# A change to a kernel

A Trainium2 kernel in Tile for eight cores. Each change is traced through the code before it is run; then its result is given, and at the end why.

## The inputs

From the reference program:

~~~python
D_MODEL = 1024
BATCH = 1
SEQ = 1024
DEPTH = 2
N_MIXERS = 2
N_A_LAYERS = (DEPTH + 1) // 2
N_B_LAYERS = DEPTH // 2
CHUNK = 128
GATE_WIDTH = D_MODEL
GATE_GROUPS = 8
GATE_GROUP_DIM = GATE_WIDTH // GATE_GROUPS
WINDOW_DILATIONS = ((128, 1), (512, 4), (2048, 16))
N_DIL_GROUPS = len(WINDOW_DILATIONS)
ATT_HEADS = 8
HEAD_DIM = 64
ATT_WIDTH = ATT_HEADS * HEAD_DIM
N_BUCKETS = 32
MAX_EXACT = N_BUCKETS // 2
REL_MAX_DISTANCE = max(w for w, _ in WINDOW_DILATIONS)
D_FF = 4 * D_MODEL
EPS = 1e-6
NEG_INF = -1e30
kernel_name = "interleaved_gmlp_dilated_attention_trunk"
_drawn_inputs = setup_float32
def setup_float32(seed: int = 0) -> dict:
    key = jax.random.key(0)
    ks = jax.random.split(key, 16)
    f32 = jnp.float32
    nrm = lambda k, shape, s: jax.random.normal(k, shape, f32) * s
    qkv_cols = 3 * N_DIL_GROUPS * ATT_HEADS * HEAD_DIM
    return {
        "x": jax.random.normal(ks[0], (BATCH, SEQ, D_MODEL), f32),
        "mix_norm_g": 1.0 + nrm(ks[1], (DEPTH, D_MODEL), 0.05),
        "mlp_norm_g": 1.0 + nrm(ks[2], (DEPTH, D_MODEL), 0.05),
        "final_norm_g": 1.0 + nrm(ks[3], (D_MODEL,), 0.05),
        "a_w_in": nrm(ks[4], (N_A_LAYERS, D_MODEL, 2 * GATE_WIDTH), D_MODEL ** -0.5),
        "a_ln_g": 1.0 + nrm(ks[5], (N_A_LAYERS, GATE_WIDTH), 0.05),
        "a_ln_b": nrm(ks[6], (N_A_LAYERS, GATE_WIDTH), 0.02),
        "a_w_s": nrm(ks[7], (N_A_LAYERS, GATE_GROUPS, CHUNK, CHUNK), CHUNK ** -0.5),
        "a_b_s": 1.0 + nrm(ks[8], (N_A_LAYERS, GATE_GROUPS, CHUNK), 0.1),
        "a_w_out": nrm(ks[9], (N_A_LAYERS, GATE_WIDTH, D_MODEL), GATE_WIDTH ** -0.5),
        "b_w_qkv": nrm(ks[10], (N_B_LAYERS, D_MODEL, qkv_cols), D_MODEL ** -0.5),
        "b_w_out": nrm(ks[11], (N_B_LAYERS, ATT_WIDTH, D_MODEL), ATT_WIDTH ** -0.5),
        "rel_bias": nrm(ks[12], (N_BUCKETS, N_DIL_GROUPS * ATT_HEADS), 0.5),
        "w_up": nrm(ks[13], (DEPTH, D_MODEL, D_FF), D_MODEL ** -0.5),
        "w_down": nrm(ks[14], (DEPTH, D_FF, D_MODEL), D_FF ** -0.5),
    }
def setup_float32(seed=0):
    import zlib
    import numpy as np
    out = dict(_drawn_inputs(seed))
    spreads = {}
    factors = {'a_ln_g': 2.7, 'a_ln_b': 6.621}
    for name, (base, spread) in spreads.items():
        noise = np.random.default_rng([zlib.crc32(name.encode()), seed]).standard_normal(out[name].shape)
        drawn = base * np.exp(spread * noise) if base else spread * noise
        out[name] = __import__('jax').numpy.asarray(drawn.astype(out[name].dtype))
    for name, factor in factors.items():
        out[name] = (out[name] * factor).astype(out[name].dtype)
    return out
def setup_inputs():
    return {k: jnp.asarray(v).astype(jnp.bfloat16) for k, v in setup_float32(0).items()}
~~~

## The kernel

This version passes the check below.

~~~python
import contextlib
import math
import ml_dtypes
import numpy as np
from concourse import bass, mybir
from concourse.libnrt import PhysicalAddress
from concourse.kernels.custom_comms.operand import DstId, remote_transfer
BF = mybir.dt.bfloat16
F32 = mybir.dt.float32
I32 = mybir.dt.int32
ACTF = mybir.ActivationFunctionType
ALU = mybir.AluOpType
AX = mybir.AxisListType
POOL = mybir.EngineType.Pool
GROUP = [list(range(8))]
D = 1024
EPS = 1e-6
NEG = -1e30
L0 = L1 = L2 = 383
def input_shard_spec():
    pair = ("core_a", "core_b")
    return {
        "x": (None, pair, None),
        "a_ln_g": (None, "hbm"),
        "a_ln_b": (None, "hbm"),
        "a_w_s": (None, "hbm", None, None),
        "a_b_s": (None, "hbm", None),
        "a_w_out": (None, "hbm", None),
        "w_up": (None, None, "hbm"),
        "w_down": (None, "hbm", None),
    }
def _bucket(dist):
    dist = np.asarray(dist)
    nf = np.maximum(dist, 1).astype(np.float32)
    large = 16 + (np.log(nf / 16) / math.log(2048 / 16) * 16).astype(np.int32)
    return np.where(dist < 16, dist, np.minimum(large, 31))
def _consts():
    c = np.zeros((128, 4, 128), np.float32)
    c[:, 0] = np.eye(128)
    for r in range(4):
        for k in range(32):
            t = 4 * k + r
            p = 32 * r + k
            c[127 - t, 1, p] = 1.0
            c[32 * r + 31 - k, 2, p] = 1.0
            c[p, 3, : t + 1] = 1.0
    n = L0 + L1 + L2
    hot = np.zeros((32, n), np.float32)
    neg = np.full((1, n), NEG, np.float32)
    def put(col, dist):
        hot[int(_bucket(np.array([dist]))[0]), col] = 1.0
        neg[0, col] = 0.0
    for i in range(L0):
        if 0 <= 255 - i <= 128:
            put(i, 255 - i)
    for i in range(L1):
        d = 255 - i
        if 0 <= d <= 128:
            put(L0 + i, 4 * d)
        if d >= 0 and d % 4 == 0:
            put(L0 + L1 + i, 4 * d)
    b = ml_dtypes.bfloat16
    return c.reshape(128, 512).astype(b), hot.astype(b), neg.astype(b)
def kernel(tc, ins, outs):
    nc = tc.nc
    PE, DVE, ACT, SP, GP = nc.tensor, nc.vector, nc.scalar, nc.sync, nc.gpsimd
    cpack, hot, neg = _consts()
    cpack_d = nc.inline_tensor(cpack, name="k_cpack")
    hot_d = nc.inline_tensor(hot, name="k_hot")
    neg_d = nc.inline_tensor(neg, name="k_neg")
    pid = nc.sync.partition_id()
    par = pid % 2
    def dep(later, earlier):
        tc.add_manual_dep(
            later.ins,
            earlier.ins.name,
            mybir.DependencyInfo(mybir.DependencyClass.Sync, mybir.DependencyReason.DATA),
            reason="queue order",
        )
    def after(later, earlier):
        tc.add_manual_dep(
            later.ins,
            earlier.ins.name,
            mybir.DependencyInfo(mybir.DependencyClass.NoSync, mybir.DependencyReason.DATA),
            reason="engine order",
        )
    class InOrder:
        def __init__(self, eng):
            self.eng, self.prev = eng, None
        def __getattr__(self, name):
            call = getattr(self.eng, name)
            def issue(*args, **kw):
                i = call(*args, **kw)
                if self.prev is not None:
                    after(i, self.prev)
                self.prev = i
                return i
            return issue
    with contextlib.ExitStack() as st:
        cp = st.enter_context(tc.sbuf_pool(name="cp", bufs=1))
        wp = st.enter_context(tc.sbuf_pool(name="wp", bufs=20))
        dp = st.enter_context(tc.tile_pool(name="dp", bufs=1, space=bass.MemoryType.DRAM))
        ps = st.enter_context(tc.psum_pool(name="ps", bufs=4))
        pst = contextlib.ExitStack()
        pb_ = [pst.enter_context(tc.psum_pool(name="pac0", bufs=4))]
        cur = [cp]
        def sb(shape, dt, name, tag=None, bufs=None):
            return cur[0].tile(shape, dt, name=name, tag=tag or name, bufs=bufs)
        def keep(shape, dt, name, tag=None, bufs=None):
            return cp.tile(shape, dt, name=name, tag=tag or name, bufs=bufs)
        def mm(shape=(128, 512), dt=F32):
            return ps.tile(list(shape), dt, name="mm", tag="mm", bufs=4)
        def acc():
            return pb_[0].tile([128, 1024], F32, name="acc", tag="acc", bufs=2)
        def acs():
            return [pb_[0].tile([128, 512], F32, name="ac", tag="ac", bufs=4) for _ in range(2)]
        def tr(shape):
            return mm(shape, BF)
        ones = keep([128, 128], BF, "ones")
        DVE.memset(ones[:], 1.0)
        epsc = keep([128, 1], F32, "epsc")
        DVE.memset(epsc[:], EPS)
        zt = keep([128, 512], BF, "zt")
        DVE.memset(zt[:], 0.0)
        def fill(n):
            for _ in range(n):
                PE.matmul(mm()[:], zt[:, 0:128], zt[:], start=True, stop=True)
        warm = keep([128, 1], F32, "warm")
        ACT.activation(warm[:], epsc[:], ACTF.Sqrt)
        fill(10)
        hO, rO, gO = ([keep([128, 512], F32, f"hO{f}") for f in range(2)], [keep([128, 1], F32, f"rO{f}") for f in range(2)], [keep([128, 512], BF, f"gO{f}") for f in range(2)])
        for f in range(2):
            for z in (hO[f], rO[f], gO[f]):
                GP.memset(z[:], 0.0)
        stA = contextlib.ExitStack()
        cur[0] = stA.enter_context(tc.sbuf_pool(name="pa", bufs=1))
        cpk = keep([128, 4, 128], BF, "cpk")
        ACT.dma_start(out=cpk[:], in_=cpack_d[:, :].rearrange("p (a f) -> p a f", a=4))
        ident, permA, permB, tril = (cpk[:, i, :] for i in range(4))
        gn = sb([32, 128], BF, "gn")
        ACT.dma_start(out=gn[0:16], in_=ins["mix_norm_g"].rearrange("l (kt p) -> (l kt) p", p=128))
        ACT.dma_start(out=gn[16:32], in_=ins["mlp_norm_g"].rearrange("l (kt p) -> (l kt) p", p=128))
        x16 = [sb([128, D], BF, f"x16_{s}") for s in range(2)]
        xv = ins["x"][0].rearrange("(c kk r) d -> c r kk d", c=2, r=4)
        for s in range(2):
            c = par if s == 0 else 1 - par
            SP.dma_start(out=x16[s][:], in_=xv[bass.ds(c, 1)])
        stream = []
        def piece(out, in_, depth=3):
            d = SP.dma_start(out=out, in_=in_)
            stream.append(d)
            if depth and len(stream) > depth:
                dep(d, stream[-1 - depth])
            return d
        def chunk(t, src, depth=3):
            n = t.shape[1] // 2
            a = piece(t[:, 0:n], src[:, 0:n], depth)
            piece(t[:, n : 2 * n], src[:, n : 2 * n], depth)
            return a
        wuv = ins["a_w_in"][0].rearrange("(kt p) f -> p kt f", p=128)
        wv = [wp.tile([128, 4, 512], BF, name="w", tag="w") for _ in range(2)]
        wu = [wp.tile([128, 4, 512], BF, name="w", tag="w") for _ in range(2)]
        for i in range(2):
            SP.dma_start(out=wv[i][:], in_=wuv[:, 4 * i : 4 * i + 4, bass.ds(par * 512 + 1024, 512)])
        for i in range(2):
            SP.dma_start(out=wu[i][:], in_=wuv[:, 4 * i : 4 * i + 4, bass.ds(par * 512, 512)])
        def bcast(t, row, n, eng):
            eng.dma_start(out=t[:], in_=bass.AP(row.tensor, row.offset, [[0, 128], [1, n]]))
        wsn = sb([128, 4, 128], BF, "wsn")
        wsv = ins["a_w_s"][0].rearrange("g (kk r) s -> r kk g s", r=4)
        for r in range(4):
            SP.dma_start(out=wsn[32 * r : 32 * r + 32], in_=wsv[r])
        bsr = sb([128, 4, 128], BF, "bsr")
        GP.memset(bsr[:], 0.0)
        SP.dma_start(out=bsr[0:1], in_=ins["a_b_s"][:, :, :])
        lng = sb([128, 512], BF, "lng")
        lnb = sb([128, 512], BF, "lnb")
        bcast(lng, ins["a_ln_g"][0], 512, SP)
        bcast(lnb, ins["a_ln_b"][0], 512, SP)
        wo_d = ins["a_w_out"][0].rearrange("(ct p) n -> p ct n", p=128)
        wo = [wp.tile([128, 2, 1024], BF, name="w", tag="w") for _ in range(2)]
        hold_wo = [chunk(wo[i], wo_d[:, 2 * i : 2 * i + 2, :]) for i in range(2)][1]
        def load_up(layer, depth=3):
            up_d = ins["w_up"][layer].rearrange("(kt p) f -> p kt f", p=128)
            up = [wp.tile([128, 8, 256], BF, name="w", tag="w") for _ in range(8)]
            parts = [chunk(up[c], up_d[:, :, 256 * c : 256 * c + 256], depth) for c in range(8)]
            return up, parts
        def load_dn(layer, depth=3):
            dn_d = ins["w_down"][layer].rearrange("(m p) n -> p m n", p=128)
            dn = [wp.tile([128, 2, 1024], BF, name="w", tag="w") for _ in range(8)]
            parts = [chunk(dn[c], dn_d[:, 2 * c : 2 * c + 2, :], depth) for c in range(8)]
            return dn, parts
        up0, parts = load_up(0)
        hold_up0 = parts[3]
        hots = keep([32, L0 + L1 + L2], BF, "hots")
        negs = keep([1, L0 + L1 + L2], BF, "negs")
        rel = keep([32, 3], BF, "rel")
        SP.dma_start(out=hots[:], in_=hot_d[:, :])
        SP.dma_start(out=negs[:], in_=neg_d[:, :])
        SP.dma_start(out=rel[:], in_=ins["rel_bias"].rearrange("b (g h) -> b g h", h=8)[:, :, bass.ds(pid, 1)].rearrange("b g h -> b (g h)"), allow_slow_non_contiguous=True)
        dn0, parts = load_dn(0)
        fdn0 = parts[0]
        uid = [0]
        junk = keep([128, D], BF, "junk")
        def small(n=1, name="sm"):
            uid[0] += 1
            return keep([128, n], F32, f"{name}{uid[0]}")
        def sumsq(src, p0, p1, out):
            n = src.shape[-1]
            ACT.activation(junk[p0:p1, 0:n], src, ACTF.Square, scale=1.0 / 32.0, accum_out=out)
        def rstd_act(ms, p0, p1):
            r = small()
            ACT.activation(r[p0:p1], ms, ACTF.Sqrt, bias=epsc[p0:p1])
            DVE.reciprocal(r[p0:p1], r[p0:p1])
            return r
        def rstd_dve(cols, dve=DVE):
            n = len(cols)
            a, x, t = small(n), small(n), small(n)
            for i, m in enumerate(cols):
                dve.tensor_scalar(a[:, i : i + 1], m, EPS, 256.0, ALU.add, ALU.mult)
            for i in range(n):
                dve.tensor_scalar(x[:, i : i + 1].bitcast(I32), a[:, i : i + 1].bitcast(I32), -0.5, 0x5F3759DF, ALU.mult, ALU.add)
            for c in (3.0, 12.0):
                for i in range(n):
                    X, T = x[:, i : i + 1], t[:, i : i + 1]
                    dve.scalar_tensor_tensor(T, X, a[:, i : i + 1], X, ALU.mult, ALU.mult)
                for i in range(n):
                    X, T = x[:, i : i + 1], t[:, i : i + 1]
                    dve.scalar_tensor_tensor(X, T, c, X, ALU.subtract, ALU.mult)
            return x
        def pair_move(cc, sem, moves):
            for arm in tc.SwitchCoreId([POOL], n=128):
                pd = PhysicalAddress.from_phys(int(arm) ^ 1)
                to = DstId(rid=arm.pa.rid, pnc=pd.pnc)
                w = 16 // len(moves)
                cc.remote_dma_fused(
                    [
                        remote_transfer(
                            dst_ids=[to],
                            dma_engine_mask=((1 << w) - 1) << (w * i),
                            remote_sem=sem.sem,
                            src=s,
                            dst=d,
                        )
                        for i, (s, d) in enumerate(moves)
                    ]
                )
        def pair_send(moves):
            dsts = [d for _, d in moves]
            with tc.collective(replica_groups=GROUP, shared_outs=dsts, sems=1, alternate_barrier_sems=True) as cc:
                pair_move(cc, cc.sems[0], moves)
                return cc.wait_inc(cc.sems[0], 16, acquire=dsts)
        def pair_send2(moves):
            dsts = [d for _, d in moves]
            with tc.collective(replica_groups=GROUP, shared_outs=dsts, sems=len(moves), alternate_barrier_sems=True) as cc:
                for i, m in enumerate(moves):
                    pair_move(cc, cc.sems[i], [m])
                return [cc.wait_inc(cc.sems[i], 16, acquire=[d]) for i, d in enumerate(dsts)]
        def chip_send(dst, src, **kw):
            with tc.collective(replica_groups=GROUP, shared_outs=[dst], sems=1, alternate_barrier_sems=True) as cc:
                inc = cc.remote_dma_broadcast_einops(dst, src, remote_sem=cc.sems[0], **kw)
                return cc.wait_inc(cc.sems[0], inc, acquire=[dst])
        gT = keep([128, 32], F32, "gT")
        t = tr([128, 32])
        PE.transpose(t[:], gn[:], ident[0:32, 0:32])
        DVE.tensor_copy(gT[:], t[:])
        def gcol(which, half=None):
            c0 = 8 * which + (4 * half if half is not None else 0)
            n = 4 if half is not None else 8
            return gT[:, c0 : c0 + n].unsqueeze(2).broadcast_to([128, n, 128])
        def to_feat(src, which, half, dst):
            t = tr([128, 4, 128])
            for k in range(4):
                kt = 4 * half + k
                PE.transpose(t[:, k, :], src[:, 128 * kt : 128 * kt + 128], ident)
            return DVE.tensor_tensor(dst, t[:], gcol(which, half), ALU.mult)
        yta = sb([128, 2, 8, 128], BF, "yta")
        stats = sb([128, 4, 6], F32, "stats")
        vg = [sb([128, 512], BF, f"vg{s}") for s in range(2)]
        ra = []
        for s in range(2):
            ss = small()
            sumsq(x16[s][:], 0, 128, ss[:])
            ra.append(rstd_act(ss[:], 0, 128))
        ys_ = [keep([128, D], BF, f"ya{s}", "y", 2) for s in range(2)]
        pv = [mm(), mm()]
        def vproj(s, kts):
            for kt in kts:
                PE.matmul(pv[s][:], yta[:, s, kt, :], wv[kt // 4][:, kt % 4, :], start=kt == 0, stop=kt == 7)
        y = ys_[0]
        DVE.tensor_scalar(y[:], x16[0][:], ra[0][:], None, ALU.mult)
        to_feat(y, 0, 0, yta[:, 0, 0:4])
        t = tr([128, 4, 128])
        for k in range(4):
            PE.transpose(t[:, k, :], y[:, 512 + 128 * k : 640 + 128 * k], ident)
        for k in range(4):
            ACT.mul(yta[:, 0, 4 + k], t[:, k, :], gT[:, 4 + k : 5 + k])
        y = ys_[1]
        DVE.tensor_scalar(y[:], x16[1][:], ra[1][:], None, ALU.mult)
        vproj(0, range(0, 4))
        to_feat(y, 0, 0, yta[:, 1, 0:4])
        vproj(0, range(4, 8))
        lastev = to_feat(y, 0, 1, yta[:, 1, 4:8])
        vproj(1, range(8))
        P, V, A = InOrder(PE), InOrder(DVE), InOrder(ACT)
        for s in range(2):
            A.activation(vg[s][:], pv[s][:], ACTF.Gelu)
            bst = V.bn_stats(stats[:, s, :], vg[s][:])
        pair_send([(stats[:, 0:2], stats[:, 2:4])])
        wsm = sb([128, 4, 128], BF, "wsm")
        for g in range(4):
            w_ = V.tensor_tensor(wsm[:, g, :].rearrange("p (r kk) -> p r kk", r=4), wsn[:, g, :].rearrange("p (kk r) -> p r kk", r=4), tril.rearrange("p (kk r) -> p r kk", r=4), ALU.mult)
        wst = sb([128, 4, 128], BF, "wst")
        ut = sb([128, 4, 2, 128], BF, "ut")
        pu = [mm([128, 2, 2, 128]) for _ in range(2)]
        def uproj(ct):
            first = None
            for kt in range(8):
                last = P.matmul(pu[ct // 2][:, ct % 2], wu[kt // 4][:, kt % 4, 128 * ct : 128 * ct + 128], yta[:, :, kt, :], start=kt == 0, stop=kt == 7)
                first = first or last
            return first, last
        def gate(c2):
            cs = slice(2 * c2, 2 * c2 + 2)
            return A.activation(ut[:, cs], pu[c2][:], ACTF.Gelu)
        uproj(0)
        uproj(1)
        gate(0)
        u2, l2 = uproj(2)
        t = tr([128, 4, 128])
        for g in range(4):
            x_ = P.transpose(t[:, g, :], wsm[:, g, :], ident)
        A.copy(wst[:], t[:])
        u3, l3 = uproj(3)
        gate(1)
        def hs(nh):
            return slice(512 * nh, 512 * nh + 512)
        pt = [sb([128, 4, 128], BF, f"pt{s}") for s in range(2)]
        h = keep([128, D], F32, "h")
        h16 = keep([128, D], BF, "h16")
        aown = acs()
        mix = [mm([128, 4, 128]) for _ in range(2)]
        mv = small(4, "mv").rearrange("p (s c) -> p s c", s=2)
        bag = V.bn_aggr(mv[:, 1, :], stats[:, 1:3, :])
        dep(hold_wo, bst)
        V.bn_aggr(mv[:, 0, :], stats[:, 0:4:3, :])
        r = rstd_dve([mv[:, 0, 1:2], mv[:, 1, 1:2]], V)
        nmr = small(2)
        V.scalar_tensor_tensor(nmr[:], mv[:, :, 0], -1.0, r[:], ALU.mult, ALU.mult)
        vc = [sb([128, 512], BF, f"vc{s}") for s in range(2)]
        V.tensor_scalar(vc[1][:], vg[1][:], r[:, 1:2], nmr[:, 1:2], ALU.mult, ALU.add)
        A.activation(vc[0][:], vg[0][:], ACTF.Identity, bias=nmr[:, 0:1], scale=r[:, 0:1])
        for s in (1, 0):
            V.tensor_tensor(vc[s][:], vc[s][:], lng[:], ALU.mult)
        prev, last = l3, None
        for s in (1, 0):
            p = mix[s]
            x_ = P.matmul(p[:], ones[:], bsr[:].rearrange("p g (kk r) -> p g r kk", r=4), start=True, stop=False)
            for g in range(4):
                P.matmul(p[:, g, :], lnb[:, 128 * g : 128 * g + 128], wst[:, g, :], start=False, stop=False)
            for g in range(4):
                prev = P.matmul(p[:, g, :], vc[s][:, 128 * g : 128 * g + 128], wst[:, g, :], start=False, stop=g == 3)
            V.tensor_tensor(pt[s][:], p[:], ut[:, :, s, :], ALU.mult)
        for nh in range(2):
            x_ = P.matmul(aown[nh][:], ident, x16[0][:, hs(nh)], start=True, stop=False)
        recv = [sb([128, 512], BF, f"recvA{nh}") for nh in range(2)]
        sndA = [sb([128, 512], BF, f"sndA{nh}") for nh in range(2)]
        aoth = acs()
        for nh in range(2):
            for ct in range(4):
                P.matmul(aoth[nh][:], pt[1][:, ct, :], wo[ct // 2][:, ct % 2, hs(nh)], start=ct == 0, stop=ct == 3)
            cpA = A.copy(sndA[nh][:], aoth[nh][:])
        gotA = pair_send2([(sndA[nh][:], recv[nh][:]) for nh in range(2)])
        dep(hold_up0, cpA)
        for nh in range(2):
            for ct in range(4):
                P.matmul(aown[nh][:], pt[0][:, ct, :], wo[ct // 2][:, ct % 2, hs(nh)], start=False, stop=ct == 3)
        def enter_mlp(a, base, layer):
            hT = [keep([128, 8, 128], BF, f"hT{o}_{layer}", f"hT{o}", 1) for o in range(2)]
            for nh in range(2):
                DVE.tensor_tensor(h16[:, hs(nh)], a[nh][:], base[nh], ALU.add)
                t = tr([128, 4, 128])
                for k in range(4):
                    kt = 4 * nh + k
                    PE.transpose(t[:, k, :], h16[:, 128 * kt : 128 * kt + 128], ident)
                if nh == 0:
                    for k in range(4):
                        ACT.mul(hT[0][:, k], t[:, k, :], gT[:, 16 + k : 17 + k])
                else:
                    last = DVE.tensor_tensor(hT[0][:, 4:8], t[:], gcol(2, 1), ALU.mult)
            got = pair_send([(hT[0][:], hT[1][:])])
            if layer == 0:
                dep(fdn0, got)
            ss = small(2)
            for nh in range(2):
                after(DVE.tensor_tensor(h[:, hs(nh)], a[nh][:], base[nh], ALU.add), last)
                sumsq(h[:, hs(nh)], 0, 128, ss[:, nh : nh + 1])
            r2 = small()
            DVE.scalar_tensor_tensor(r2[:], ss[:, 0:1], EPS, ss[:, 1:2], ALU.add, ALU.add)
            DVE.reciprocal(r2[:], r2[:])
            if layer == 0:
                ACT.activation(warm[:], r2[:], ACTF.Exp, scale=0.0)
            return hT, r2
        def relu2(dst, p):
            rl = keep([128, 512], BF, "rl", "rl", 2)
            ACT.activation(rl[:], p, ACTF.Relu)
            DVE.tensor_tensor(dst, rl[:].rearrange("p (a b) -> p a b", b=dst.shape[-1]), rl[:].rearrange("p (a b) -> p a b", b=dst.shape[-1]), ALU.mult)
        hT, r2 = enter_mlp(aown, [q[:] for q in recv], 0)
        stA.close()
        cur[0] = st.enter_context(tc.sbuf_pool(name="pb", bufs=1))
        wq = sb([128, 8, 9, 64], BF, "wq")
        wq_d = ins["b_w_qkv"][0].rearrange("(kt p) (c h e) -> p kt c h e", p=128, c=9, h=8)
        for i, c in enumerate((0, 1, 3, 4, 2, 5, 6, 7, 8)):
            piece(wq[:, :, i, :], wq_d[:, :, c, bass.ds(pid, 1), :].rearrange("p k h e -> p k (h e)"))
        gfin = keep([128, D], BF, "gfin")
        def bias_tables():
            LT = L0 + L1 + L2
            vec = sb([1, LT], BF, "vec")
            for i in range(3):
                o = L0 * i
                p = mm([1, 512])
                PE.matmul(p[:, 0:L0], rel[:, i : i + 1], hots[:, o : o + L0], start=True, stop=True)
                DVE.tensor_tensor(vec[:, o : o + L0], p[:, 0:L0], negs[:, o : o + L0], ALU.add)
            vecd = dp.tile([1, LT], BF, name="vecd")
            ACT.dma_start(out=vecd[:], in_=vec[:])
            bt0 = sb([128, 256], BF, "bt0")
            vd = vecd[:]
            ACT.dma_start(out=bt0[:], in_=bass.AP(vd.tensor, vd.offset, [[1, 128], [1, 256]]))
            bt12 = sb([128, 2, 352], BF, "bt12")
            for r4 in range(4):
                ACT.dma_start(out=bt12[32 * r4 : 32 * r4 + 32], in_=bass.AP(vd.tensor, vd.offset + L0, [[1, 32], [L1, 2], [1, 352]]))
            return bt0, bt12
        def up_bank(p, up, ms, src, first):
            steps = [(mi, kt) for mi in range(len(ms)) for kt in range(8)]
            if first:
                steps = [(mi, kt) for kt in range(4) for mi in range(len(ms))] + [(mi, kt) for mi in range(len(ms)) for kt in range(4, 8)]
            prev = None
            for i, (mi, kt) in enumerate(steps):
                m = ms[mi]
                x_ = PE.matmul(
                    p[:, mi, :],
                    up[m // 2][:, kt, 128 * (m % 2) : 128 * (m % 2) + 128],
                    src[:, kt, :],
                    start=i == 0 if first else kt == 0,
                    stop=i == len(steps) - 1 if first else kt == 7,
                )
                if first and prev is not None:
                    after(x_, prev)
                prev = x_
        h1 = [keep([128, 16, 128], BF, f"h1_{o}_0", f"h1_{o}", 1) for o in range(2)]
        for o in range(2):
            if o == 1:
                bt0, bt12 = bias_tables()
            for m4 in range(4):
                p = mm([128, 4, 128])
                up_bank(p, up0, range(4 * m4, 4 * m4 + 4), hT[o], o == 0 and m4 == 0)
                relu2(h1[o][:, 4 * m4 : 4 * m4 + 4, :], p[:].rearrange("p a b -> p (a b)"))
        def down(a, src, dn, nh, ms=range(16), cs=None):
            for m in ms:
                last = PE.matmul(a[:, 0 : (cs.stop - cs.start) if cs else 512], src[:, m, :], dn[m // 2][:, m % 2, cs or hs(nh)], start=m == 0, stop=m == 15)
            return last
        ev = sb([128, 4, 8, 2, 128], BF, "ev", "ev", 1)
        snd = [keep([128, 512], BF, f"snd0{nh}", f"snd{nh}", 2) for nh in range(2)]
        rcv = [keep([128, 512], BF, f"rcv0{nh}", f"rcv{nh}", 2) for nh in range(2)]
        ysd = [sb([128, 2, 128], BF, f"ysd{q}") for q in range(4)]
        sp2 = small(4)
        ao = [mm(), mm()]
        for nh in range(2):
            down(ao[nh], h1[1], dn0, nh)
            ACT.copy(snd[nh][:], ao[nh][:])
        pair_send2([(snd[nh][:], rcv[nh][:]) for nh in range(2)])
        for nh in range(2):
            DVE.scalar_tensor_tensor(h[:, hs(nh)], rcv[nh][:], r2[:], h[:, hs(nh)], ALU.mult, ALU.add)
        aw = [pb_[0].tile([128, 512], F32, name="ac", tag="ac", bufs=4) for _ in range(4)]
        settle = []
        def leave0(q, pe=PE):
            cs = slice(256 * q, 256 * q + 256)
            DVE.scalar_tensor_tensor(h16[:, cs], aw[q][:, 0:256], r2[:], h[:, cs], ALU.mult, ALU.add)
            t = tr([128, 2, 128])
            for k in range(2):
                kt = 2 * q + k
                pe.transpose(t[:, k, :], h16[:, 128 * kt : 128 * kt + 128], ident)
            last = DVE.tensor_tensor(ysd[q][:], t[:], gT[:, 8 + 2 * q : 10 + 2 * q].unsqueeze(2).broadcast_to([128, 2, 128]), ALU.mult)
            incs.append(cc.remote_dma_broadcast_einops(evs[q], ysd[q][:].rearrange("p k t -> p (k t)"), remote_sem=cc.sems[q], repeat="R p f -> S p R f"))
            if q:
                cc.wait_inc(cc.sems[q - 1], incs[q - 1], acquire=[evs[q - 1]])
            after(DVE.scalar_tensor_tensor(h[:, cs], aw[q][:, 0:256], r2[:], h[:, cs], ALU.mult, ALU.add), last)
            sumsq(h[:, cs], 0, 128, sp2[:, q : q + 1])
        rrow = sb([2, 128], BF, "rrow")
        rall = sb([2, 8, 128], BF, "rall")
        evs = [ev[:, q].rearrange("p r k t -> p r (k t)") for q in range(4)]
        incs = []
        agx = contextlib.ExitStack()
        cc = agx.enter_context(tc.collective(replica_groups=GROUP, shared_outs=evs + [rall[:]], sems=5, alternate_barrier_sems=True))
        for q in range(4):
            cs = slice(256 * q, 256 * q + 256)
            down(aw[q], h1[0], dn0, None, range(0, 8), cs)
            if q:
                leave0(q - 1)
            last_dn = down(aw[q], h1[0], dn0, None, range(8, 16), cs)
        P = InOrder(PE)
        qk2 = [mm(), mm()]
        def toks(kt, b0, b1):
            return ev[:, kt // 2, b0:b1, kt % 2, :]
        def proj1(out, w0, nh, kt):
            P.matmul(out, wq[:, kt, w0 : w0 + 2, :], toks(kt, 4 * nh, 4 * nh + 4), start=kt == 0, stop=kt == 7)
        P.prev = last_dn
        for kt in range(2):
            proj1(qk2[0][:], 4, 0, kt)
        leave0(3, P)
        ss = small()
        DVE.tensor_reduce(ss[:], sp2[:], AX.X, ALU.add)
        r = rstd_dve([ss[:]])
        V, A = InOrder(DVE), InOrder(ACT)
        pst.close()
        pb_[0] = pst.enter_context(tc.psum_pool(name="pac1", bufs=2, reuse_waits="tile"))
        qka = [acc(), acc()]
        qa = [t_[:, 0:512] for t_ in qka]
        ka = [t_[:, 512:1024] for t_ in qka]
        def proj3(nh, q, outs=(0, 1, 2)):
            for i in outs:
                out, w0 = ((qa[nh], 0), (ka[nh], 2), (qk2[nh][:], 4))[i]
                for kt in (2 * q, 2 * q + 1):
                    proj1(out, w0, nh, kt)
        proj3(0, 0, (0, 1))
        proj3(1, 0, (2, 0, 1))
        rl2 = sb([128, 2], BF, "rl2")
        DVE.tensor_copy(rl2[:, 0:1], r[:])
        DVE.tensor_tensor(rl2[:, 1:2], r[:], rl2[:, 0:1], ALU.subtract)
        p = mm([2, 128])
        proj3(0, 1, (0,))
        P.matmul(p[:], rl2[:], ident, start=True, stop=True)
        ACT.copy(rrow[:], p[:])
        incs.append(cc.remote_dma_broadcast_einops(rall[:], rrow[:], remote_sem=cc.sems[4], repeat="R p f -> S p R f"))
        cc.wait_inc(cc.sems[3], incs[3], acquire=[evs[3]])
        cc.wait_inc(cc.sems[4], incs[4], acquire=[rall[:]])
        agx.close()
        Rb = [sb([128, 4, 128], F32, f"Rb{nh}") for nh in range(2)]
        rtok = sb([128, 8], F32, "rtok")
        q01, k01 = (sb([128, 8, 128], BF, n) for n in ("q01", "k01"))
        q2, k2 = (sb([64, 8, 128], BF, n) for n in ("q2", "k2"))
        v0 = [sb([128, 4, 64], BF, f"v0{nh}") for nh in range(2)]
        v12 = [sb([128, 4, 2, 64], BF, f"v12{nh}") for nh in range(2)]
        osb = sb([128, 8, 64], BF, "osb")
        def scale_rows(nh):
            p = mm([128, 4, 128])
            P.matmul(p[:], ones[0:2], rall[:, 4 * nh : 4 * nh + 4, :], start=True, stop=True)
            return A.copy(Rb[nh][:], p[:])
        def f4(ap):
            return ap.rearrange("p (b t) -> p b t", b=4)
        def put_q2(nh):
            bs = slice(4 * nh, 4 * nh + 4)
            raw = sb([64, 512], F32, "raw", "raw", 1)
            A.mul(raw[:], qk2[nh][0:64], 0.125)
            GP.tensor_tensor(q2[:, bs, :], f4(raw[:]), Rb[nh][0:64], ALU.mult)
        def put_qk(nh):
            bs = slice(4 * nh, 4 * nh + 4)
            V.tensor_tensor(k01[:, bs, :], f4(ka[nh]), Rb[nh][:], ALU.mult)
            V.scalar_tensor_tensor(q01[:, bs, :], f4(qa[nh]), 0.125, Rb[nh][:], ALU.mult, ALU.mult)
            V.tensor_tensor(k2[:, bs, :], f4(qk2[nh][64:128]), Rb[nh][64:128], ALU.mult)
        def val_feat(nh, p=None, kts=range(8)):
            if p is None:
                p = mm([128, 4, 128])
            for kt in kts:
                P.matmul(p[:], wq[:, kt, 7:9, :], toks(kt, 4 * nh, 4 * nh + 4), start=kt == 0, stop=kt == 7)
            return p
        def val_feat_out(nh, p):
            vt = sb([128, 4, 4, 32], BF, "vt", "vt", 2)
            V.tensor_tensor(vt[:].rearrange("p r c k -> p c r k"), p[:].rearrange("p c (r k) -> p c r k", r=4), Rb[nh][:].rearrange("p c (r k) -> p c r k", r=4), ALU.mult)
            return vt
        def val_tok(nh):
            p = mm([128, 4, 64])
            for b in range(4):
                for kt in range(8):
                    P.matmul(p[:, b, :], toks(kt, 4 * nh + b, 4 * nh + b + 1).rearrange("p b t -> p (b t)"), wq[:, kt, 6, :], start=kt == 0, stop=kt == 7)
            return p
        def val_tok_out(nh, p):
            V.tensor_tensor(v0[nh][:], p[:], rtok[:, 4 * nh : 4 * nh + 4].unsqueeze(2).broadcast_to([128, 4, 64]), ALU.mult)
        def val_turn(nh, vt):
            t = tr([128, 4, 128])
            for r4 in range(4):
                P.transpose(t[:, r4, :], vt[:, r4].rearrange("p c k -> p (c k)"), ident)
            A.copy(v12[nh][:].rearrange("p r g d -> p r (g d)"), t[:])
        pr, rden, ptA, ptB, spx = {}, {}, {}, {}, {}
        def dims(b):
            w0 = 256 if b else 128
            nb = 4 if b < 4 else 8
            return w0, nb, 32 * nb, 512 - 32 * nb, 512 + w0 + 32 * nb
        def S(b):
            w0, nb, nk, s0, s1 = dims(b)
            spx[b] = sp = acc()
            j0 = 256 - 32 * (b + 1)
            g1, g0, g2 = sp[:, s0:512], sp[:, 512 : 512 + w0], sp[:, 512 + w0 : s1]
            b0 = bt0[:, 256 - w0 : 256].rearrange("p (b kk r) -> p b r kk", kk=32, r=4)
            P.matmul(g1, permB, bt12[:, 0, j0 : j0 + nk], start=True, stop=False)
            P.matmul(g0, permA, b0, start=True, stop=False)
            P.matmul(g2, permB, bt12[:, 1, j0 : j0 + nk], start=False, stop=False)
            kb = b - 1 if b else 0
            rs = [slice(32 * r4, 32 * r4 + 32) for r4 in range(4)]
            for r in rs:
                P.matmul(g1[r], q01[64:128, b, r], k01[64:128, 0:nb, r], start=False, stop=True)
            for r in rs:
                P.matmul(g0[r], q01[0:64, b, r], k01[0:64, kb : b + 1, :], start=False, stop=False)
            for r in rs:
                P.matmul(g2[r], q2[:, b, r], k2[:, 0:nb, r], start=False, stop=True)
        nms = {}
        def top(b):
            w0, nb, nk, s0, s1 = dims(b)
            nms[b] = sb([128, 1], F32, "nm", "nm", 3)
            V.tensor_reduce(nms[b][:], spx[b][:, s0:s1], AX.X, ALU.max, negate=True)
        def ex(b):
            w0, nb, nk, s0, s1 = dims(b)
            pr[b] = sb([128, 768], BF, "pr", "pr", 3)
            den = sb([128, 1], F32, "den", "den", 3)
            A.activation(pr[b][:, 0 : s1 - s0], spx[b][:, s0:s1], ACTF.Exp, bias=nms[b][:], accum_out=den[:])
            rden[b] = sb([128, 1], F32, "rden", "rden", 3)
            return den
        def T(b, den):
            w0, nb, nk, s0, s1 = dims(b)
            nt = (s1 - s0) // 128
            nv = nt // 2
            ptA[b] = sb([128, 3, 128], BF, "ptA", "ptA", 2)
            ptB[b] = sb([128, 3, 128], BF, "ptB", "ptB", 2)
            tA, tB = tr([128, nv, 128]), tr([128, nt - nv, 128])
            for i in range(nt):
                P.transpose(tA[:, i, :] if i < nv else tB[:, i - nv, :], pr[b][:, 128 * i : 128 * i + 128], ident)
            V.tensor_copy(ptA[b][:, 0:nv], tA[:])
            def second():
                A.copy(ptB[b][:, 0 : nt - nv], tB[:])
            V.reciprocal(rden[b][:], den[:])
            return second
        def PV(b):
            w0, nb, nk, s0, s1 = dims(b)
            nt = (s1 - s0) // 128
            nv = nt // 2
            lhs = [ptA[b][:, i, :] for i in range(nv)] + [ptB[b][:, i, :] for i in range(nt - nv)]
            op = mm([128, 64])
            n0, nm_ = w0 // 128, nb // 4
            v0t = [v0[j // 4][:, j % 4, :] for j in range(b + 1 - n0, b + 1)]
            gm = [(nm_ + i, [v] * 4) for i, v in enumerate(v0t)]
            gm += [(m, [v12[m][:, r4, 0, :] for r4 in range(4)]) for m in range(nm_)]
            gm += [(nm_ + n0 + m, [v12[m][:, r4, 1, :] for r4 in range(4)]) for m in range(nm_)]
            gm.sort(key=lambda e: e[0])
            for j, (i, vs) in enumerate(gm):
                for r4 in range(4):
                    rs = slice(32 * r4, 32 * r4 + 32)
                    P.matmul(op[rs], lhs[i][:, rs], vs[r4], start=j == 0, stop=j == len(gm) - 1)
            V.tensor_scalar(osb[:, b, :], op[:], rden[b][:], None, ALU.mult)
        hlo = keep([128, D], BF, "hlo", "hlo", 1)
        GP.tensor_tensor(hlo[:], h[:], h16[:], ALU.subtract)
        proj3(0, 1, (1, 2))
        proj3(0, 2)
        rcp = scale_rows(0)
        p = mm([128, 8])
        for b in range(8):
            P.matmul(p[:, b : b + 1], rall[:, b, :], ones[0:2, 0:1], start=True, stop=True)
        A.copy(rtok[:], p[:])
        proj3(0, 3)
        scale_rows(1)
        put_q2(0)
        put_qk(0)
        vf = val_feat(0)
        S(1)
        top(1)
        e1 = ex(1)
        vtok = val_tok(0)
        vt = val_feat_out(0, vf)
        val_tok_out(0, vtok)
        proj3(1, 1)
        val_turn(0, vt)
        T(1, e1)()
        S(2)
        top(2)
        e2 = ex(2)
        proj3(1, 2)
        PV(1)
        T(2, e2)()
        S(3)
        top(3)
        e3 = ex(3)
        proj3(1, 3)
        put_qk(1)
        PV(2)
        T(3, e3)()
        put_q2(1)
        vtok = val_tok(1)
        PV(3)
        val_tok_out(1, vtok)
        vf = val_feat(1, None, range(0, 4))
        den = {}
        S(4)
        top(4)
        den[4] = ex(4)
        val_feat(1, vf, range(4, 8))
        vt = val_feat_out(1, vf)
        S(5)
        top(5)
        val_turn(1, vt)
        seq = [4, 5, 6, 7, 0]
        for i, b in enumerate(seq):
            nxt, nx2 = seq[i + 1 : i + 2], seq[i + 2 : i + 3]
            for j in nx2:
                S(j)
                top(j)
            if i:
                PV(seq[i - 1])
            for j in nxt:
                den[j] = ex(j)
            T(b, den[b])()
        PV(0)
        row = ins["final_norm_g"][:]
        fgf = SP.dma_start(out=gfin[:], in_=bass.AP(row.tensor, row.offset, [[0, 128], [1, D]]))
        bo = [wp.tile([128, 2, 1024], BF, name="w", tag="w") for _ in range(2)]
        bo_d = ins["b_w_out"][0].rearrange("(ct p) n -> p ct n", p=128)
        fbo = None
        for i in range(2):
            f = chunk(bo[i], bo_d[:, 2 * i : 2 * i + 2, :], 6)
            fbo = fbo or f
        dep(fbo, rcp)
        dep(fgf, rcp)
        up1, _ = load_up(1, 6)
        dn1, pdn1 = load_dn(1, 6)
        A.activation(warm[:], den[0][:], ACTF.Sqrt)
        pst.close()
        pb_[0] = st.enter_context(tc.psum_pool(name="pac2", bufs=4, reuse_waits="tile"))
        a = acs()
        for nh in range(2):
            P.matmul(a[nh][:], ident, h16[:, hs(nh)], start=True, stop=False)
            P.matmul(a[nh][:], ident, hlo[:, hs(nh)], start=False, stop=False)
        oall = sb([128, 8, 64], BF, "oall")
        a2a = chip_send(oall[:], osb[:], rearrange="R p S f -> S p R f")
        ot = [sb([128, 2, 128], BF, f"ot{i}") for i in range(2)]
        for i in range(2):
            t = tr([128, 2, 128])
            for c in range(2):
                ct = 2 * i + c
                P.transpose(t[:, c, :], oall[:, 2 * ct : 2 * ct + 2, :].rearrange("p a b -> p (a b)"), ident)
            (V.tensor_copy if i == 0 else A.copy)(ot[i][:], t[:])
        for nh in range(2):
            for ct in range(4):
                P.matmul(a[nh][:], ot[ct // 2][:, ct % 2, :], bo[ct // 2][:, ct % 2, hs(nh)], start=False, stop=ct == 3)
        hT = [keep([128, 8, 128], BF, f"hT{o}_1", f"hT{o}", 1) for o in range(2)]
        hb = keep([128, D], BF, "hb", "hlo", 1)
        dep(pdn1[6], A.copy(hb[:, 0:512], a[0][:]))
        A.copy(hb[:, 512:1024], a[1][:])
        for nh in range(2):
            t = tr([128, 4, 128])
            for k in range(4):
                kt = 4 * nh + k
                P.transpose(t[:, k, :], hb[:, 128 * kt : 128 * kt + 128], ident)
            for k0 in ((0, 2) if nh == 0 else (0,)):
                k1 = k0 + 2 if nh == 0 else 4
                c0 = 24 + 4 * nh
                V.tensor_tensor(hT[0][:, 4 * nh + k0 : 4 * nh + k1], t[:, k0:k1], gT[:, c0 + k0 : c0 + k1].unsqueeze(2).broadcast_to([128, k1 - k0, 128]), ALU.mult)
        pair_send([(hT[0][:], hT[1][:])])
        ss = small(2)
        for nh in range(2):
            V.tensor_copy(h[:, hs(nh)], a[nh][:])
            ACT.activation(junk[:, 0:512], a[nh][:], ACTF.Square, scale=1.0 / 32.0, accum_out=ss[:, nh : nh + 1])
        r2 = small()
        DVE.scalar_tensor_tensor(r2[:], ss[:, 0:1], EPS, ss[:, 1:2], ALU.add, ALU.add)
        DVE.reciprocal(r2[:], r2[:])
        h1 = [keep([128, 16, 128], BF, f"h1_{e}_1", f"h1_{e}", 1) for e in range(2)]
        fin = sb([128, 2, 8, 512], BF, "fin", "ev", 1)
        ov = outs[0][0].rearrange("(R kk r) (c d) -> r c kk R d", kk=32, r=4, c=2)
        h1x = h1[1][:].rearrange("p m (f w t) -> p m f w t", f=2, w=2)
        for f in range(2):
            t0 = 64 + 32 * f
            for j in range(2):
                q = slice(64 * j + 32, 64 * j + 64)
                DVE.tensor_copy(hO[f][q], h[t0 : t0 + 32, hs(j)])
                DVE.tensor_copy(rO[f][q], r2[t0 : t0 + 32])
        gL = sb([128, 512], BF, "gL")
        pairs = sb([128, 128], F32, "pairs")
        for j in range(2):
            GP.tensor_copy(gL[64 * j : 64 * j + 64], gfin[64 * j : 64 * j + 64, hs(j)])
            GP.tensor_tensor(pairs[:, 64 * j : 64 * j + 64], ident[:, 0:64], ident[:, 64:128], ALU.add)
        def up_half(e):
            cs = slice(64 * e, 64 * e + 64)
            for o in (0, 1):
                for m8 in range(2):
                    p = mm([128, 8, 64])
                    up_bank(p, up1, range(8 * m8, 8 * m8 + 8), hT[o][:, :, cs], e == 0 and o == 0 and m8 == 0)
                    ms = slice(8 * m8, 8 * m8 + 8)
                    if e == 0:
                        relu2(h1[0][:, ms, 64 * o : 64 * o + 64], p[:].rearrange("p a b -> p (a b)"))
                    else:
                        rl = keep([128, 512], BF, "rl", "rl", 2)
                        ACT.activation(rl[:], p[:].rearrange("p a b -> p (a b)"), ACTF.Relu)
                        for f in range(2):
                            v = rl[:].rearrange("p (m f t) -> p m f t", m=8, f=2)[:, :, f]
                            DVE.tensor_tensor(h1x[:, ms, f, 1 - o], v, v, ALU.mult)
        def gather(srcs, dsts, stream):
            n = len(srcs)
            with tc.collective(replica_groups=GROUP, shared_outs=dsts, sems=n, alternate_barrier_sems=True, stream=stream) as cc:
                incs = [cc.remote_dma_broadcast_einops(dsts[i], srcs[i], remote_sem=cc.sems[i], repeat="R p f -> S p R f") for i in range(n)]
                for i in range(n):
                    cc.wait_inc(cc.sems[i], incs[i], acquire=[dsts[i]])
        up_half(0)
        Q, W = InOrder(PE), InOrder(DVE)
        a = acs() + [mm()]
        hy = keep([128, D], F32, "hy")
        sq = small(3)
        cuts = [slice(0, 512), slice(512, 896), slice(896, 1024)]
        snds = [keep([128, 512], BF, f"snd1{i}", f"snd{i}", 2 if i < 2 else 1) for i in range(3)]
        rcvs = [keep([128, 512], BF, f"rcv1{i}", f"rcv{i}", 2 if i < 2 else 1) for i in range(3)]
        got = [rcvs[i][0:64, 0 : cs.stop - cs.start] for i, cs in enumerate(cuts)]
        with tc.collective(replica_groups=GROUP, shared_outs=got, sems=3, alternate_barrier_sems=True, stream="pair") as cc:
            for i, cs in enumerate(cuts):
                n = cs.stop - cs.start
                for m in range(16):
                    Q.matmul(a[i][:, 0:n], h1[0][:, m, :], dn1[m // 2][:, m % 2, cs], start=m == 0, stop=m == 15)
                ACT.copy(snds[i][64:128, 0:n], a[i][64:128, 0:n])
                pair_move(cc, cc.sems[i], [(snds[i][64:128, 0:n], got[i])])
                if i:
                    cc.wait_inc(cc.sems[i - 1], 16, acquire=[got[i - 1]])
            cc.wait_inc(cc.sems[2], 16, acquire=[got[2]])
        for i, cs in enumerate(cuts):
            n = cs.stop - cs.start
            H = h[0:64, cs]
            W.scalar_tensor_tensor(H, a[i][0:64, 0:n], r2[0:64], H, ALU.mult, ALU.add)
            W.scalar_tensor_tensor(H, got[i], r2[0:64], H, ALU.mult, ALU.add)
            sumsq(H, 0, 64, sq[0:64, i : i + 1])
            W.tensor_tensor(hy[0:64, cs], H, gfin[0:64, cs], ALU.mult)
        ss = small()
        W.scalar_tensor_tensor(ss[0:64], sq[0:64, 0:1], sq[0:64, 1:2], sq[0:64, 2:3], ALU.add, ALU.add)
        r = rstd_act(ss[0:64], 0, 64)
        y = [keep([128, 512], BF, f"ye{c}", "y", 2) for c in range(2)]
        DVE.tensor_scalar(y[0][0:64], hy[0:64, 0:512], r[0:64], None, ALU.mult)
        ACT.mul(y[1][0:64], hy[0:64, 512:1024], r[0:64])
        parts = [(slice(32 * i, 32 * i + 32), c) for c in range(2) for i in range(2)]
        up_half(1)
        gather([y[c][q] for q, c in parts], [fin[q, c] for q, c in parts], "early")
        for q, c in parts:
            SP.dma_start(out=ov[q.start // 32, c], in_=fin[q, c])
        cuts = [slice(0, 384), slice(384, 512)]
        accs = [acs() for _ in range(2)]
        def down_late(f, i, ms):
            cs = cuts[i]
            for m in ms:
                for j in range(2):
                    Q.matmul(accs[f][i][64 * j : 64 * j + 64, 0 : cs.stop - cs.start], h1[1][:, m, 64 * f : 64 * f + 64], dn1[m // 2][:, m % 2, 512 * j + cs.start : 512 * j + cs.stop], start=m == 0, stop=m == 15)
        def swap_late(f, m0, more=()):
            snds = [keep([128, 512], BF, f"sndL{f}{i}", f"snd{i}", 2) for i in range(2)]
            got = [[gO[f][64 * j + 32 : 64 * j + 64, cs] for j in range(2)] for cs in cuts]
            with tc.collective(replica_groups=GROUP, shared_outs=got[0] + got[1] + [d for _, d in more], sems=2 + len(more), alternate_barrier_sems=True, stream="pair") as cc:
                for i, cs in enumerate(cuts):
                    n = cs.stop - cs.start
                    down_late(f, i, range(0 if i else m0, 16))
                    ACT.copy(snds[i][:, 0:n], accs[f][i][:, 0:n])
                    pair_move(cc, cc.sems[i], [(snds[i][64 * j : 64 * j + 32, 0:n], got[i][j]) for j in range(2)])
                    if i:
                        cc.wait_inc(cc.sems[0], 16, acquire=got[0])
                cc.wait_inc(cc.sems[1], 16, acquire=got[1])
                incs = [cc.remote_dma_broadcast_einops(d, y_, remote_sem=cc.sems[2 + i], repeat="R p f -> S p R f") for i, (y_, d) in enumerate(more)]
                for i, (y_, d) in enumerate(more):
                    cc.wait_inc(cc.sems[2 + i], incs[i], acquire=[d])
        sql = [small(2) for _ in range(2)]
        hyL = {}
        def own_late(f):
            for i, cs in enumerate(cuts):
                W.scalar_tensor_tensor(hO[f][:, cs], accs[f][i][:, 0 : cs.stop - cs.start], rO[f][:], hO[f][:, cs], ALU.mult, ALU.add)
        def add_late(f, i):
            H, cs = hO[f][:, cuts[i]], cuts[i]
            W.scalar_tensor_tensor(H, gO[f][:, cs], rO[f][:], H, ALU.mult, ALU.add)
            sumsq(H, 0, 128, sql[f][:, i : i + 1])
        def scaled(f):
            hyL[f] = keep([128, 512], F32, f"hyL{f}", "hyL", 2)
            W.tensor_tensor(hyL[f][:], hO[f][:], gL[:], ALU.mult)
        def norm_late(f):
            p = mm([128, 1])
            for i in range(2):
                Q.matmul(p[:], pairs[:], sql[f][:, i : i + 1], start=i == 0, stop=i == 1)
            r = small()
            ACT.activation(r[:], p[:], ACTF.Sqrt, bias=epsc[:])
            W.reciprocal(r[:], r[:])
            return r
        def out_late(f, r):
            yL, last = rows_late(f, r)
            send_late(f, yL)
            return last
        def rows_late(f, r):
            yL = [keep([128, 512], BF, f"yL{f}{j}", *((("hlo", 1), ("yl", 1))[j] if f else ("y", 2))) for j in range(2)]
            W.tensor_scalar(yL[0][32:64], hyL[f][32:64], r[32:64], None, ALU.mult)
            if f:
                last = ACT.mul(yL[1][96:128], hyL[f][96:128], r[96:128])
            else:
                last = W.tensor_scalar(yL[1][96:128], hyL[f][96:128], r[96:128], None, ALU.mult)
            return yL, last
        def ends_late(f, yL):
            return [(yL[j][64 * j + 32 : 64 * j + 64], fin[64 + 32 * j : 96 + 32 * j, f]) for j in range(2)]
        def send_late(f, yL):
            srcs, dsts = zip(*ends_late(f, yL))
            gather(list(srcs), list(dsts), f"late{f}")
        swap_late(0, 0)
        own_late(0)
        add_late(0, 0)
        add_late(0, 1)
        scaled(0)
        down_late(1, 0, range(12))
        yL0, fy = rows_late(0, norm_late(0))
        swap_late(1, 12, ends_late(0, yL0))
        own_late(1)
        add_late(1, 0)
        add_late(1, 1)
        scaled(1)
        last = out_late(1, norm_late(1))
        for f in range(2):
            for j in range(2):
                d = (SP if f == 0 or j == 0 else ACT).dma_start(out=ov[2 + f, j], in_=fin[64 + 32 * j : 96 + 32 * j, f])
                if f == 0 and j == 1:
                    dep(d, last)
~~~

## The check

Each version is built for the chip and then run in the instruction-level simulator with its race detector on. The run must end, and the outputs must be finite and agree with the reference within bounds. A version can fail by a data race, a semaphore race, a deadlock, NaN or inf, wrong values, a read of memory that it has not written, or a refusal by the build. The simulator fills memory that was never written with NaN and refuses most reads of bytes that still belong to an earlier tile. Tile gives a tile its slot at its first write; tiles of one tag take their slots in the order in which the code first writes them, while other ready work may be reordered; a deadlock over slots is found when the kernel is built. The race detector takes semaphore waits and drains, with what follows from them, as order. Queue order serves between TensorE's matmuls and transposes, except in the row-tile case below; on another engine it does not order a compute instruction's write after an earlier compute instruction's read, whatever the distance. It also counts as data races, when nothing orders them, two engines on one PSUM bank and 32-partition quadrant, reads included; two matmuls from different row tiles of one tiling mode into one bank and quadrant; and two Pool instructions in which different Q7 cores both read or both write the same 16 partitions, the cores being counted from each operand's start partition. A wait on an engine's compute instruction covers its earlier compute instructions. Most reads of SBUF or PSUM bytes last written under another tensor's name are refused, padding included.

## Change 1, to the kernel above

~~~diff
--- before.py
+++ after.py
@@ -770,6 +770,8 @@
                 DVE.tensor_copy(hO[f][q], h[t0 : t0 + 32, hs(j)])
                 DVE.tensor_copy(rO[f][q], r2[t0 : t0 + 32])
         gL = sb([128, 512], BF, "gL")
+        both = small(2)
+        GP.memset(both[:], 0.0)
         pairs = sb([128, 128], F32, "pairs")
         for j in range(2):
             GP.tensor_copy(gL[64 * j : 64 * j + 64], gfin[64 * j : 64 * j + 64, hs(j)])
@@ -896,9 +898,15 @@
         add_late(0, 0)
         add_late(0, 1)
         scaled(0)
-        down_late(1, 0, range(12))
-        yL0, fy = rows_late(0, norm_late(0))
-        swap_late(1, 12, ends_late(0, yL0))
+        W.tensor_copy(both[32:64], sql[0][96:128])
+        W.tensor_copy(both[96:128], sql[0][32:64])
+        W.tensor_tensor(both[:], both[:], sql[0][:], ALU.add)
+        r = small()
+        W.tensor_tensor(r[:], both[:, 0:1], both[:, 1:2], ALU.add)
+        ACT.activation(r[:], r[:], ACTF.Sqrt, bias=epsc[:])
+        W.reciprocal(r[:], r[:])
+        yL0, fy = rows_late(0, r)
+        swap_late(1, 0, ends_late(0, yL0))
         own_late(1)
         add_late(1, 0)
         add_late(1, 1)
~~~

### Trace

1. The diff, hunk by hunk.
- Hunk 1 adds `both = small(2)`, a [128,2] F32 tile in pool `cp` with a fresh `sm` name. It is zeroed by `GP.memset(both[:], 0.0)`, placed before the Pool ops that build `gL` and `pairs`.
- Hunk 2 removes the early `down_late(1, 0, range(12))` and the matmul-based `norm_late(0)`, including its `mm` PSUM tile.
- It adds two quadrant copies into `both`, an add with `sql[0]`, an add of the two columns into a new `r`, a Sqrt and a reciprocal. `swap_late` now gets m0=0 instead of 12.

2. What must the sum be? `pairs` is `ident[:, 0:64]` plus `ident[:, 64:128]`, copied into both column halves, so `pairs[k, m]` is 1 when k and m agree modulo 64. The old `p[m]` was therefore sql[m] + sql[m±64], summed over columns 0 and 1. In the new code `both[32:64]` takes `sql[0][96:128]` and `both[96:128]` takes `sql[0][32:64]`. After the in-place add, row 40 holds sql[104]+sql[40] per column, and row 104 holds sql[40]+sql[104]. The column add gives the same total, and Sqrt with `bias=epsc` followed by the reciprocal matches `norm_late`. `rows_late` reads only `r[32:64]` and `r[96:128]`, which are exactly the swapped rows.

3. Rows 0..31 and 64..95: are they defined? `both` is zero there from the memset. `sql[0]` is written by `sumsq(H, 0, 128, ...)` on all 128 partitions, one column per `add_late(0, i)`. `hO`, `rO` and `gO` are zeroed at the start on those rows, and `accs` is finite there because both j matmuls write 64 partitions each. So sql is 0 there, and r is 1/sqrt(EPS), about 1000, finite and unused.

4. Is every byte read from `both` and `sql[0]` written first, and is the order kept? The sql columns come from ACT via `accum_out`; the copies run on DVE, a cross-engine read after write, for which Tile generates the semaphores. Pool's memset against the DVE copies is a write-after-write between engines, tracked the same way. The DVE chain copy, add, column add is a same-engine read-after-write. The Trainium skill's VectorE page warns that the DRAIN does not make this safe; here Tile tracks it and emits the waits, and `W` adds only NoSync engine order on top. `r` goes DVE, ACT in place, DVE in place, each hop a tracked dependency. No later instruction overwrites `both`, so there is no write-after-read left open.

5. Operand legality. The copies have one SBUF input starting at partition 96 or 32 and an output at 32 or 96, 32 partitions each; earlier `DVE.tensor_copy(hO[f][q], h[t0 : t0 + 32, hs(j)])` also moves between quadrants. Could the two-input adds hit the quadrant hang? `both[:]` with `sql[0][:]`, and `both[:, 0:1]` with `both[:, 1:2]`, all start at partition 0, so neither add meets the hang condition. All are F32 in SBUF. In-place operands overlap exactly; no shifted range is involved.

6. Pool neighbours. The memset covers 128 partitions of a private tile; the next Pool op copies into `gL[0:64]`. They touch different bytes, and the memset reads nothing. The check's Pool rule concerns different cores on the same partitions: the memset and `gL` ops start at partition 0 or 64. For the j=1 copy, starting at 64, cores counted from the operand's start would differ from the memset's, but the same pattern already exists between `gL` and the `pairs` ops, which read `ident` from 0. No shared memory is added.

7. The accumulation with m0=0. For i=0 `range(0 if i else m0, 16)` is range(0,16): m=0 has `start=True`, a middle trip such as m=7 neither flag, m=15 `stop=True`. For i=1 it is also 0..15. Each j half writes `accs[1][i][64j:64j+64]`, i=0 384 columns, i=1 128 columns. Nothing is lost or doubled. The start flags for j=0 and j=1 clear different quadrants.

8. Slots. Tag `ac` has 4 buffers. First writes run `accs[0][0]`, `accs[0][1]`, `accs[1][0]`, `accs[1][1]`, the same code order as before. Could delaying `accs[1][0]` close a cycle? Its old slot holders are read by the `h` updates and copies, none of which waits on it. One `mm` tile fewer is used. `yL0` takes the two `y` slots in the same order.

9. Does anything in `swap_late(1, 0, ...)` wait on itself? Its matmuls need `h1[1]` and `dn1`. `ACT.copy` follows them, sends go to the partner, `more` sends `yL0`, which was computed before the collective. Sems stay 2+2, increments 16 per pair send, order unchanged. The removed matmul took its operand wait with it; `rows_late` now waits on the reciprocal of the new `r` alone. The `Q` chain simply goes from down_late(0) to down_late(1).

10. Space, with 32-byte padding. `wp` is 20 × 4096 = 81920. `cp` larger tiles come to 63520 and 25 smalls to 800, so 64320. `pb` comes to 66240 (`wq` 9216, `ev`/`fin` 16384, `pr` 4608 and the rest). Together 212480. The new `r` replaces the one from `norm_late(0)`, and `both` adds 32: 212512. The SBUF page's 224 KiB less 16 KiB is about 208 KiB, leaving 480 bytes. It is close, but it fits.

11. Weighing. No place yields a fault. The riskiest new access is the cross-quadrant read of `sql[0]` into `both`. It is closed by `sumsq(H, 0, 128, ...)` writing every row, by the memset, and by Tile's tracked waits. The remaining risk is the narrow space margin and any unseen reservation. The forecast is that the change passes, with equal values and less overlap on TensorE.

Verdict before the run: it passes the check (chance of passing: 90 in 100).

### Result

The version passed the check.

## Why change 1 passed

A near version read memory that it had not written, or went out of bounds:

~~~text
concourse.bass_interp.WorkerFailure: Worker process crashed during simulation: 1 (exit code 1), 2 (exit code 1), 3 (exit code 1), 4 (exit code 1), 5 (exit code 1), 6 (exit code 1), 7 (exit code 1), 8 (exit code 1)
Worker 1 raised RuntimeError: Attempt to read data for sbuf tensor sm24_4052 (id: 236) accessed memory that's partially uninitialized
(The other workers' errors are in this exception's `raised`, and on stderr.)
~~~

From that version to this one:

~~~diff
--- before.py
+++ after.py
@@ -771,4 +771,6 @@
                 DVE.tensor_copy(rO[f][q], r2[t0 : t0 + 32])
         gL = sb([128, 512], BF, "gL")
+        both = small(2)
+        GP.memset(both[:], 0.0)
         pairs = sb([128, 128], F32, "pairs")
         for j in range(2):
@@ -897,5 +899,4 @@
         add_late(0, 1)
         scaled(0)
-        both = small(2)
         W.tensor_copy(both[32:64], sql[0][96:128])
         W.tensor_copy(both[96:128], sql[0][32:64])
~~~

The easiest place to break is `W.tensor_tensor(both[:], both[:], sql[0][:], ALU.add)`. It reads all 128 partitions of `both`, while the two quadrant copies write only `both[32:64]` and `both[96:128]`. Rows 0 to 31 and 64 to 95 come from `GP.memset(both[:], 0.0)` alone.

The near version created `both = small(2)` just before those copies, without a memset. Its message says `sm24_4052` is "partially uninitialized". Counting the `small` calls in code order makes the 24th that `both`, after the two `sql` tiles as 22nd and 23rd. The message does not name the instruction, but the full-width add is the first to read `both`, so it is the refused read. The rule is the check's: a version can fail by a read of memory that it has not written, and this add's read of `both` is refused.

The other operand is safe because `sumsq(H, 0, 128, ...)` writes each `sql[0]` column on every partition. The result stays right because `pairs` added rows equal modulo 64, and the swapped copies form the same sum on rows 32 to 63 and 96 to 127, the only rows of `r` that `rows_late` reads. Tile tracks the Pool-to-Vector and ACT-to-Vector dependencies. `swap_late(1, 0, ...)` runs m from 0 to 15 for both cuts, so the removed twelve steps are not lost. Behaviour on a chip: not run.

The trace in hindsight. Step 3 decided it: "`both` is zero there from the memset", with `sumsq` covering all 128 rows of `sql[0]`.

Step 9 is false in "waits on the reciprocal of the new `r` alone": `rows_late` also reads `hyL[f]`, written by `scaled(0)`, and writes `y` slots that the early gather read.

Step 10 is false in "`pb` comes to 66240": the printed tiles give 66272, 32 bytes more, so the total is 212544 and the margin about 300, where it says "leaving 480 bytes". It still fits.

The result settles the doubts about space in the build, the Pool neighbours in step 6 and the slots in step 8.

To carry over. When a matmul over all partitions is replaced by partial-partition copies followed by a full-width add, check that every row the add reads has been written, even rows whose result nobody uses.
